# A change to a kernel

A Trainium2 kernel in raw Bass. Each change is traced through the code before it is run; then its result is given, and at the end why.

## The inputs

From the reference program:

~~~python
D_MODEL = 1024
BATCH = 1
SEQ = 256
DEPTH = 1
D_MIX = D_MODEL
N_MIXERS = 4
GROUP_W = D_MIX // N_MIXERS
HEAD_DIM = 64
N_HEADS_GROUP = GROUP_W // HEAD_DIM
QK_SCALE = HEAD_DIM ** -0.5
POOL_WINDOWS = (2, 4, 8, 16)
POOL_CH = GROUP_W // len(POOL_WINDOWS)
MAX_WINDOW = 16
RWKV_DECAY_LORA = 64
RWKV_A_LORA = 64
RWKV_GATE_LORA = 128
RWKV_COLS = 3 * GROUP_W + RWKV_DECAY_LORA + RWKV_A_LORA + RWKV_GATE_LORA
RWKV_GN_EPS = 64e-5
GLA_GATE_LORA = 16
GLA_GATE_TAU = 16.0
GLA_COLS = 4 * GROUP_W + GLA_GATE_LORA
CHUNK = 64
D_IN = GROUP_W + 4 * GROUP_W + RWKV_COLS + GLA_COLS
D_FF = 2816
NORM_EPS = 1e-6
GATE_FLOOR = 1e-30
DEPTH_2 = 2
GRID_W = 64
NA_HEADS = 16
NA_HEAD_DIM = D_MODEL // NA_HEADS
NA_WIN_H = 8
NA_WIN_W = 16
MLA_HEADS = 16
MLA_Q_LORA = D_MODEL // 4
MLA_KV_LORA = D_MODEL // 8
MLA_NOPE = 64
MLA_ROPE = 32
MLA_V = 64
ROPE_THETA = 10000.0
Q_BLOCK = 128
FFN_DIM = 2816
N_EXPERTS = 8
TOP_K = 2
EXPERT_DIM = 1792
_drawn_inputs = setup_inputs
def setup_inputs(seed=0):
    out = dict(first_inputs(seed))
    for name, value in second_inputs(seed + 1).items():
        if name != "x":
            out[name + "_2"] = value
    return out
def setup_inputs(seed=0):
    import zlib
    import numpy as np
    out = dict(_drawn_inputs(seed))
    spreads = {}
    factors = {'pool_b': 6.183,
     'rwkv_k_k': 3.78,
     'rwkv_ln_b': 8.0,
     'na_rpb_2': 4.934,
     'mla_q_norm_2': 8.0,
     'mla_kv_norm_2': 8.0,
     'final_norm_2': 5.563}
    for name, (base, spread) in spreads.items():
        noise = np.random.default_rng([zlib.crc32(name.encode()), seed]).standard_normal(out[name].shape)
        drawn = base * np.exp(spread * noise) if base else spread * noise
        out[name] = __import__('jax').numpy.asarray(drawn.astype(out[name].dtype))
    for name, factor in factors.items():
        out[name] = (out[name] * factor).astype(out[name].dtype)
    return out
~~~

## The kernel

This version passes the check below. Parts that the changes do not touch are left out, as marked.

~~~python
from itertools import zip_longest
from contextlib import ExitStack
import numpy as np
import concourse.bass as bass
from concourse import mybir
F32 = mybir.dt.float32
F32R = mybir.dt.float32r
BF16 = mybir.dt.bfloat16
U32 = mybir.dt.uint32
ALU = mybir.AluOpType
ACT = mybir.ActivationFunctionType
AX_X = mybir.AxisListType.X
P = 128
T = 256
D = 1024
KT = D // P
NB = T // P
CW = 256
CHUNK = KT * CW
FFN_UNITS = 2816 // CW
EXPERTS = 8
EXPERT_UNITS = 1792 // CW
# ... lines 23 to 31 left out
ADA_W = 384
ADA_UNITS = 2 * 6 * D // ADA_W
MODS = 6 * KT
AH = 16
GRID = 64
ROWS = T // GRID
WIN_H, WIN_W = 8, 16
QL, ROPE, QH = 256, 32, 96
EPS = 1e-6
# ... lines 41 to 54 left out
def shape_constants():
# ... lines 56 to 94 left out
    def pack(parts):
        at, where = 0, {}
# ... lines 97 to 101 left out
class Lane:
    def __init__(self, sem):
        self.sem, self.n, self.queue, self.seen = sem, 0, [], {}
    def mark(self):
        return (self.sem, self.n)
    def wait(self, *marks):
        for m in marks:
            if m is None:
                continue
            sem, value = m
            if value > 0 and self.seen.get(sem.name, 0) < value:
                self.seen[sem.name] = value
                self.queue.append(lambda e, s=sem, v=value: e.wait_ge(s, v))
    def step(self, make, *after):
        self.wait(*after)
        self.n += 1
        self.queue.append(lambda e: make(e).then_inc(self.sem, 1))
        return self.mark()
# ... lines 120 to 129 left out
def build_program(nc, a, out):
    (_, MAIN), (_, ATT) = shape_constants()
    stack = ExitStack()
    with stack:
        def sb(name, shape, dt=F32, ctx=stack):
            return ctx.enter_context(nc.sbuf_tensor("sb_" + name, shape, dt))
        def sem(name):
            return stack.enter_context(nc.semaphore(name))
        bank = [stack.enter_context(nc.psum_tensor(f"bank{i}", [P, 512], F32)) for i in range(8)]
        pe, act, dve, pool, sp = (Lane(sem("done_" + n)) for n in ("pe", "act", "dve", "pool", "sp"))
# ... lines 140 to 142 left out
        x = sb("x", [P, NB, D])
        xn = sb("xn", [P, KT, T])
# ... lines 145 to 156 left out
        cst = sb("cst", [P, sum(n for _, n in MAIN.values())])
# ... lines 158 to 164 left out
        def C(name, p0=0, p1=P):
            at, n = MAIN[name]
            return cst[p0:p1, at:at + n]
# ... lines 168 to 170 left out
        def dma(lane, dst, src, name, *after):
            s = sem("in_" + name)
# ... lines 173 to 183 left out
        s_raw = [sem(f"raw_landed{s}") for s in range(3)]
        s_hi = [sem(f"high_ready{s}") for s in range(3)]
        s_lo = [sem(f"low_ready{s}") for s in range(3)]
        s_used = [sem(f"weights_used{s}") for s in range(3)]
# ... lines 188 to 194 left out
        got_x = [dma(sp, x[:, 0, :], a["x"][:, 0, :], "x0")]
# ... lines 196 to 198 left out
        m_eps = [pool.step(lambda e, i=i, v=v: e.memset(epss[:, i:i + 1], v)) for i, v in enumerate((EPS, GN_EPS))]
# ... lines 200 to 205 left out
        def high(e, s, n):
            e.wait_ge(s_raw[s], 16 * n + 16)
            e.wait_ge(s_used[s], n + 1)
            e.activation(whi[s][:, :], raw[s][:, :], ACT.Copy).then_inc(s_hi[s], 1)
# ... lines 210 to 235 left out
        def wtile(s, at):
            return whi[s][:, at:at + P], wlo[s][:, at:at + P]
# ... lines 238 to 247 left out
        def inv_root(dst, src, scale, eps, *after):
            bias = epss[:, 0:1] if eps == EPS else epss[:, 1:2]
            m = act.step(lambda e: e.activation(dst, src, ACT.Sqrt, bias=bias, scale=scale), *after)
            return dve.step(lambda e: e.reciprocal(dst, dst), m)
        def split_xn(m):
            parts = []
            for k in range(0, KT, 2):
                mh = act.step(lambda e, k=k: e.activation(xhi[:, k:k + 2, :], xn[:, k:k + 2, :], ACT.Copy),
                              *(m[k:k + 2] if isinstance(m, list) else (m,)))
                ml = dve.step(lambda e, k=k: e.tensor_tensor(xlo[:, k:k + 2, :], xn[:, k:k + 2, :],
                                                             xhi[:, k:k + 2, :], ALU.subtract), mh)
                parts += [ml, ml]
            return parts
        s_acc, s_sum, s_scaled = sem("accumulated"), sem("residual_added"), sem("gate_applied")
        s_sq, s_part, s_root, s_inv, s_diag = (
# ... lines 263 to 269 stand in the diff
        squares = [h[:, :, :].rearrange("p k t -> p (k t)"), xn[:, 4:6, :].rearrange("p k t -> p (k t)")]
        def root_table(e):
            e.activation(root[:, 0:1], epss[:, 0:1], ACT.Sqrt).then_inc(s_dummy, 1)
        def advance(acc, form, row=None, m_row=None, scale_row=None, m_scale=None, end=False):
            s0, g0, q0, d0, t0 = (tally[n] for n in ("sum", "scaled", "stat", "diag", "table"))
            adds = 0 if form is None else 4
            tally["sum"] += adds + (4 if scale_row is not None else 0)
            tally["scaled"] += 4 if form == "row" else 0
            tally["stat"] += 1
            tally["diag"] += 0 if scale_row is not None else NB
            tables = tally["table"]
            def v_add(e, i):
                b, f = HALVES[i]
                src, dst = bank[i][:, :], halves(x, b, f)
                e.wait_ge(*acc[i])
                if form == "half":
                    e.scalar_tensor_tensor(dst, src, 0.5, dst, ALU.mult, ALU.add).then_inc(s_sum, 1)
                elif form == "plain":
                    e.tensor_tensor(dst, src, dst, ALU.add).then_inc(s_sum, 1)
                else:
                    t = (sq if f else rstd)[:, :, :].rearrange("p k t -> p (k t)")
                    if i == 0:
                        e.wait_ge(*m_row)
                    e.tensor_tensor(t, src, row[:, f * 512:(f + 1) * 512], ALU.mult).then_inc(s_scaled, 1)
                    e.wait_ge(s_scaled, g0 + i + 1)
                    e.tensor_tensor(dst, t, dst, ALU.add).then_inc(s_sum, 1)
            def v_part(e, b):
                e.wait_ge(s_sq, 4 * q0 + 2 * b + 1)
                e.tensor_scalar(part[:, b:b + 1], sums[:, b, 0:1], EPS, None, ALU.add).then_inc(s_part, 1)
            def v_inverse(e, b):
                e.wait_ge(s_root, NB * q0 + b + 1)
                e.reciprocal(root[:, b:b + 1], root[:, b:b + 1]).then_inc(s_inv, 1)
                e.wait_ge(s_inv, NB * q0 + b + 1)
                if scale_row is None:
                    e.tensor_scalar(diag(b), ident, root[:, b:b + 1], None, ALU.mult).then_inc(s_diag, 1)
# ... lines 305 to 323 left out
            def a_square(e, i):
                b, f = HALVES[i]
                if adds:
                    at = i + 1
                    if scale_row is not None and i == 3:
                        at += 2
                    e.wait_ge(s_sum, s0 + at)
                else:
                    e.wait_ge(*acc[i])
                if 4 * q0 + i > 1:
                    e.wait_ge(s_sq, 4 * q0 + i - 1)
                e.activation(squares[f], halves(x, b, f), ACT.Square, scale=1.0 / 32,
                             accum_out=sums[:, b, f:f + 1]).then_inc(s_sq, 1)
            def a_root(e, b):
                e.wait_ge(s_part, NB * q0 + b + 1)
                e.wait_ge(s_sq, 4 * q0 + 2 * b + 2)
                e.activation(root[:, b:b + 1], sums[:, b, 1:2], ACT.Sqrt, bias=part[:, b:b + 1]).then_inc(s_root, 1)
            def act_part(e):
                if tables:
                    e.wait_ge(s_dummy, tables)
                for b in range(NB):
                    a_square(e, 2 * b)
                    a_square(e, 2 * b + 1)
                    a_root(e, b)
            dve.plain(dve_part)
            act.plain(act_part)
            at = s0 + adds
            if scale_row is None:
                return [(s_sum, s0 + i + 1) for i in range(4)] if adds else acc
# ... lines 353 to 361 stand in the diff
                for b in range(NB):
                    e.wait_ge(s_diag, d0 + b + 1)
                    for i in range(4):
                        if b == 0 and i == 2:
                            e.wait_ge(*added[3])
                        for k in (i, i + 4):
                            l = e.matmul(tile(k)[:, b * P:(b + 1) * P], x[:, b, k * P:(k + 1) * P], diag(b),
                                         start=True, stop=True)
                        if b == NB - 1:
                            l.then_inc(s_turned, 1)
            def act_alone(e):
# ... lines 373 to 384 stand in the diff
                        act_at[k // 4](e)
                    if k < 4:
                        e.wait_ge(s_turned, t0 + k + 1)
                    elif not keep:
                        e.wait_ge(s_low, x0 + k - 3)
                    kw = {"scale": gain(k)}
                    if shift is not None:
                        kw["bias"] = shift(k)
                    e.activation((xn if keep else xhi)[:, k, :], tile(k), ACT.Identity, **kw).then_inc(s_xn, 1)
            def dve_part(e):
                for k in range(KT):
                    if k % 4 == 0 and dve_at:
                        dve_at[k // 4](e)
                    e.wait_ge(s_xn, x0 + k + 1)
                    if not keep:
                        e.scalar_tensor_tensor(xlo[:, k, :], tile(k), gain(k), xhi[:, k, :],
                                               ALU.mult, ALU.subtract).then_inc(s_low, 1)
                    else:
                        e.tensor_copy(xhi[:, k, :], xn[:, k, :]).then_inc(s_high, 1)
                        e.wait_ge(s_high, tally_high[0] + k + 1)
                        e.tensor_tensor(xlo[:, k, :], xn[:, k, :], xhi[:, k, :], ALU.subtract).then_inc(s_low, 1)
            if keep == "alone":
# ... lines 407 to 413 stand in the diff
            pe.plain(pe_part)
            act.plain(act_part)
            dve.plain(dve_part)
            return [(s_low, x0 + k + 1) for k in range(KT)]
        def norm(acc, form, gain, shift, keep, act_at=(), dve_at=(), **kw):
            return spread(advance(acc, form, **kw), gain, shift, keep, act_at, dve_at)
        s_silu, s_mult, s_hhi, s_hlo = sem("silu_done"), sem("mult_done"), sem("h_high"), sem("h_low")
        s_ada_raw, s_ada, s_chain, s_adr = sem("ada_landed"), sem("ada_partial"), sem("ada_chain"), sem("ada_summed")
        s_ctmp = sem("h_before_weighting")
        units_before = [0]
        GATE, UP, MODP = bank[4], bank[5], bank[7]
        def ffn(w, n, ada_first, ada_n, parts, following, ada_after=None, weight=None, rolled=False, prelude=None, halved=None,
                also=None):
# ... lines 427 to 439 left out
            acc0 = tally["acc"]
            tally["acc"] += 3
            acc = [(s_acc, acc0 + i + 1) for i in range(3)] + [(s_used[A_], na + n + 2)]
            if following:
# ... lines 444 to 448 left out
                tally["table"] += 1
# ... lines 450 to 457 left out
            def a_hhi(e, j):
# ... lines 459 to 461 left out
                e.activation(hbuf(j)[0][:, :, :], h[:, :, :], ACT.Copy).then_inc(s_hhi, 1)
# ... lines 463 to 482 left out
            def v_ada(e, j, ks):
# ... lines 484 to 488 left out
                for k in ks:
                    if k == 0:
                        l = e.tensor_scalar(ada_acc[:, :], ada_raw[:, 0, :], cact[:, 0:1], None, ALU.mult)
                    else:
                        e.wait_ge(s_chain, g * (KT - 1) + k)
                        l = e.scalar_tensor_tensor(ada_acc[:, :], ada_raw[:, k, :], cact[:, k:k + 1], ada_acc[:, :],
                                                   ALU.mult, ALU.add)
                    l.then_inc(s_ada if k == KT - 1 else s_chain, 1)
            def p_ada(e, j):
                g = ada_first + j
                e.wait_ge(s_ada, g + 1)
                for i in range(ADA_W // P):
                    at = g * (ADA_W // P) + i
                    l = e.matmul(MODP[:, at:at + 1], ada_acc[:, i * P:(i + 1) * P], ones[:, 0:1], start=True, stop=True)
# ... lines 503 to 527 left out
            def p_down(e, j, s, nth, last=False):
# ... lines 529 to 532 left out
                for k in range(2):
                    for i, (b, f) in enumerate(HALVES):
                        cols = slice(k * D + f * 512, k * D + (f + 1) * 512)
# ... lines 536 to 719 left out
        s_out = sem("stored")
        def finish(acc, form, row, m_row, final, m_final):
            added = advance(acc, form, row, m_row, final, m_final)
            def sp_finish(e):
                for i, (b, f) in enumerate(HALVES):
# ... lines 725 to 728 left out
        def fork(flag, m_flag, fits, general):
# ... lines 730 to 734 left out
            counts = dict(tally)
            base = [(l.n, dict(l.seen), l.queue) for l in lanes]
            ways = []
            for way in (fits, general):
                for z, was in zip(counters, kept):
                    z[:] = was
                tally.update(counts)
# ... lines 742 to 745 left out
            for i, (l, (_, _, before)) in enumerate(zip(lanes, base)):
# ... lines 747 to 755 left out
        def gate_rows(wanted):
# ... lines 757 to 759 left out
            def follow(i):
                n = i // 2
                if i % 2 == 0 and n < len(pieces):
                    layer, part_, dst, f = pieces[n]
                    at = part_ * KT + 4 * f
                    made[n] = pool.step(lambda e: e.tensor_tensor(
                        flat.rearrange("p (k c) -> p k c", c=P),
                        ident.rearrange("p (k c) -> p k c", k=1).broadcast_to([P, 4, P]),
                        mod[:, layer, at:at + 4].rearrange("p (k c) -> p k c", c=1).broadcast_to([P, 4, P]),
                        ALU.mult), summed.get(n - 1))
                if i % 2 == 1 and n < len(pieces):
                    summed[n] = pe.step(lambda e: e.matmul(bank[6][:, :], ones, flat, start=True, stop=True),
                                        made[n], kept.get(n - 1))
                if i % 2 == 0 and 0 < n <= len(pieces):
                    _, _, dst, f = pieces[n - 1]
                    kept[n - 1] = act.step(lambda e: e.activation(dst[:, f * 512:(f + 1) * 512], bank[6][:, :],
                                                                  ACT.Copy), summed[n - 1])
# ... lines 777 to 779 left out
        tally["table"] += 1
# ... lines 781 to 785 left out
        s_half = [sem("first_half_" + n) for n in ("landed", "high", "low")]
# ... lines 787 to 791 left out
        def open_high(e, i):
            if i == 0:
                e.wait_ge(s_half[0], 16)
                e.activation(whi[0][:, 0:HALF], raw[0][:, 0:HALF], ACT.Copy).then_inc(s_half[1], 1)
            else:
                e.wait_ge(s_raw[0], 16)
                e.activation(whi[0][:, HALF:], raw[0][:, HALF:], ACT.Copy).then_inc(s_hi[0], 1)
# ... lines 799 to 809 left out
        m = norm([got_x[b] for b, _ in HALVES], None, lambda k: V("norm_ffn1", k), None, False,
# ... lines 811 to 816 left out
        acc = ffn(a["ffn1"], FFN_UNITS, 0, FFN_UNITS, m, chunks["w_in"][:2], halved=s_half[2])
        m = norm(acc, "half", lambda k: V("norm_mix", k), None, True)
        for l in (pe, act, dve, pool):
            l.wait(got_cst)
        acc = token_mixer(env, m)
        m = norm(acc, "plain", lambda k: V("norm_ffn2", k), None, False)
        flat_xn = xn[:, :, :].rearrange("p k t -> p (k t)")
        nf = a["rows"][0:1, :]
        m_nf = dma(pool, flat_xn[:, 0:D], bass.AP(tensor=nf.tensor, offset=nf.offset, ap=[[0, P], [1, D]]),
                   "norm_final", m[-1])
        early = {}
        acc = ffn(a["ffn2"], FFN_UNITS, FFN_UNITS, FFN_UNITS, m, chunks["na_qk"][:2], ada_after=m[-1],
                  also=lambda e, j: early["bias"](e, j))
        def take_mod(layer, pieces):
            b = VEC["b_ada_2"] + layer * MODS
            mt = dve.step(lambda e: e.tensor_tensor(mod[:, layer, :], MODP[:, layer * MODS:(layer + 1) * MODS],
                                                    vec[:, b:b + MODS], ALU.add), (s_adr, pieces))
            for i in (1, 4):
                sl = mod[:, layer, i * KT:(i + 1) * KT]
                mt = dve.step(lambda e, sl=sl: e.tensor_scalar_add(sl, sl, 1.0), mt)
            act.wait(mt)
            dve.wait(mt)
        def M(layer, i):
            return lambda k: mod[:, layer, i * KT + k:i * KT + k + 1]
        take_mod(0, 2 * FFN_UNITS)
        mx = advance(acc, "half", scale_row=flat_xn[:, 0:D], m_scale=m_nf)
        m = norm(mx, None, M(0, 1), M(0, 0), True)
        acc, m_row = neighbourhood(env, early, m)
        m = norm(acc, "row", M(0, 4), M(0, 3), True, row=spare[:, 0:D], m_row=m_row)
        s_kept = sem("second_gate_kept")
        def keep_row(e, m=m):
            e.wait_ge(*m[-1])
            e.activation(flat_xn[:, 0:D], spare[:, D:2 * D], ACT.Copy).then_inc(s_kept, 1)
# ... lines 850 to 856 stand in the diff
        C_, w_moe = turn[0], a["moe"]
        for s, n, src in ((C_, uses[C_], w_moe[0, 2]), (A_, na + 1, w_moe[1, 0]), (B_, nb + 1, w_moe[1, 1])):
            sp.plain(lambda e, s=s, n=n, src=src: load(e, s, n, src))
        with ExitStack() as ctx:
            row = spare[:, 2 * D:3 * D]
            R = router(env, ctx, m_row2, m)
            def dense():
                comb, mc = combination(env, R)
                act.wait(R["low"], (R["gathered"][1], 4))
                dve.wait(R["low"])
                parts = split_xn(m)
                for l in (pe, dve):
                    l.wait(mc)
                acc = ffn(a["moe"], EXPERTS * EXPERT_UNITS, 0, 0, parts, [], rolled=True, weight=lambda j: (
                    comb[:, bass.ds(j // EXPERT_UNITS, 1), :] if not isinstance(j, int) else
                    comb[:, j // EXPERT_UNITS:j // EXPERT_UNITS + 1, :]).broadcast_to([P, 2, T]))
                final = sb("final_row", [P, D], ctx=ctx)
                fr = a["rows"][1:2, :]
                m_final = dma(pool, final[:, :], bass.AP(tensor=fr.tensor, offset=fr.offset, ap=[[0, P], [1, D]]),
                              "final_norm", *scratch_free[0])
                finish(acc, "row", row, m_row2, final[:, :], m_final)
            def sparse():
                acc, final, m_final = dispatched(env, ctx, R, row, m_row2)
                finish(acc, None, None, None, final, m_final)
# ... lines 881 to 888 left out
def token_mixer(env, m_in):
    a, sb, bank, pe, act, dve, pool = (env[n] for n in ("a", "sb", "bank", "pe", "act", "dve", "pool"))
    C, V, ident, ones, dma, meet = (env[n] for n in ("C", "V", "ident", "ones", "dma", "meet"))
    linear, square_sum, inv_root, rstd, y = (env[n] for n in ("linear", "square_sum", "inv_root", "rstd", "xn"))
    with ExitStack() as outer:
# ... lines 894 to 925 left out
        for z in (own["sc"], lent["sc"], *own["qpad"]):
            m_zero = pool.step(lambda e, z=z: e.memset(z, 0.0), m_in[-1])
        rstd3 = two(spare[:, 0:GT * T])
        def evac(c, b, m):
            dst = p[:, 2 * c:2 * c + 2, :]
            src = b[:, :].rearrange("p (k t) -> p k t", k=2)
            if c % 2:
                return act.step(lambda e: e.activation(dst, src, ACT.Copy), m)
            return dve.step(lambda e: e.tensor_copy(dst, src), m)
        em = linear([(w, "channels") for w in env["chunks"]["w_in"]], evac, m_in, env["chunks"]["w_out"][:2])
        for k in range(KT):
            mga = pe.step(lambda e, k=k: e.matmul(bank[3][0:GLA_LORA, 0:T], wga[:, k, :], y[:, k, :],
                                                  start=k == 0, stop=k == KT - 1), w_lora[4], m_in[-1])
        mga = act.step(lambda e: e.activation(ga[:, :], bank[3][0:GLA_LORA, 0:T], ACT.Copy), mga)
# ... lines 940 to 958 left out
        def AC(o, i, f, *after, bias=None, scale=None):
            kw = {}
            if bias is not None:
                kw["bias"] = bias
            if scale is not None:
                kw["scale"] = scale
# ... lines 965 to 974 left out
        def gated_attention(bufs, banks, q, k, g, vt, dst, *after):
            cumg, ex, qpad, sc, tok = (bufs[n] for n in ("cumg", "ex", "qpad", "sc", "tok"))
            b_sc, b_out = banks[0:2], banks[2]
            mb = [dve.step(lambda e, i=i: e.tensor_tensor_scan(
                cumg[:, i, :], unit[:, :], g[:, i, :], 0.0, ALU.mult, ALU.add), *after) for i in range(GT)]
# ... lines 980 to 985 left out
            def decay(n):
# ... lines 987 to 998 left out
                m3 = AC(e_, e_, ACT.Exp, m1, m2)
# ... lines 1000 to 1006 left out
            def pairs(n):
                w, qz = levels[n], qpad[n % 2]
                lhs, *wait = ready[n]
                for ti in range(GT):
                    bk = bank[b_sc[ti]]
                    for blk in range(NB if w < P else 1):
                        tb = blk if w < P else 1
                        m = MM(bk[:, blk * T:(blk + 1) * T], lhs[:, ti * T + blk * P:ti * T + (blk + 1) * P],
                               qz[:, :, ti, tb * P:(tb + 1) * P], True, True, *wait, copied.get(n - 1))
# ... lines 1016 to 1049 left out
        def ln_floor(dst, src, tmp, *after):
# ... lines 1051 to 1053 left out
            m3 = AC(dst, src, ACT.Ln, m2)
# ... lines 1055 to 1090 left out
        def gla():
# ... lines 1092 to 1095 left out
            m3 = STT(tmp2, gate2, -1.0, gate2, ALU.mult, ALU.min, m2)
# ... lines 1097 to 1118 left out
        with ExitStack() as c3:
# ... lines 1120 to 1146 left out
            for i in range(8):
                m3 = STT(rw[:, i, :], sh[:, i, :], V("rwkv_mu", i), rw[:, i, :], ALU.mult, ALU.add, m1, m2)
# ... lines 1149 to 1226 left out
            outs = {}
            def bc(z, n):
                return z.rearrange("p (n t) -> p n t", n=1).broadcast_to([P, n, P])
            def tile_stages(ti):
# ... lines 1231 to 1238 left out
                for blk in range(NB):
# ... lines 1240 to 1243 left out
                    for hh in range(2):
                        m3 = MM(bc_[:, hh * P:(hh + 1) * P], qr[:, ti, 0, hh, ts], bp[:, ti, ts], True, True, free[2])
# ... lines 1246 to 1262 left out
                for n, (hh, blk) in enumerate(probs):
                    mr1 = act.step(lambda e, n=n, blk=blk, hh=hh: e.activation(yy[:, n, 0:HD], kkt[:, blk, tc(hh)],
                                                                             ACT.Copy), m_it)
                zs = bank[6][:, ti * T:(ti + 1) * T].rearrange("p (n v) -> p n v", v=HD)
                mr = act.step(lambda e: e.activation(yy[:, :, HD:P], zs, ACT.Copy), mz, m_it)
                outs["z"] = mr
                yield
                for w in (2, 4, 8, 16, 32):
                    for n in range(4):
                        mx = MM(ba[:, n * P:(n + 1) * P], akt[:, n, :], inv[:, n, :], True, True, ml, m_i, *free)
                    if w < 32:
                        ml = TT(pool, akt, abt, bc(C(f"level{2 * w}"), 4), ALU.mult, mx)
                    mx = AC(xx, n4(ba), ACT.Copy, mx, m_it, m_i)
                    yield
                    for n in range(4):
                        mb_ = MM(bc_[:, n * P:(n + 1) * P], xx[:, n, :], invt[:, n, :], True, True, mx, m_it)
# ... lines 1279 to 1288 left out
                for n, (hh, blk) in enumerate(probs):
# ... lines 1290 to 1293 left out
                for hh in range(2):
                    mqq = TT(dve, qq[hs(hh)], bb_[hs(hh), 0:T], qr[hs(hh), ti, 1, hh, :], ALU.add, mq_)
                mo_ = AC(oo[:, ti, :], bc_[:, 0:T], ACT.Copy, mo_)
# ... lines 1297 to 1308 left out
                for c in range(NCH - 1):
                    for hh in range(2):
                        e0 = c * RCHUNK + RCHUNK - 1
                        m3_ = STT(mc_[hs(hh), c, :], ident[hs(hh), hh * HD:(hh + 1) * HD],
                                  wi[hs(hh), ti, e0:e0 + 1], ba[hs(hh), c * HD:(c + 1) * HD],
                                  ALU.mult, ALU.add, m2)
# ... lines 1315 to 1317 left out
                for c in (1, 2):
# ... lines 1319 to 1321 left out
                    ms_ = TT(dve, st[:, c + 1, :], ba[:, c * HD:(c + 1) * HD], st[:, c + 1, :], ALU.add, mm_)
# ... lines 1323 to 1327 left out
                outs[ti] = TT(dve, oo[:, ti, RCHUNK:], bb_[:, RCHUNK:T], oo[:, ti, RCHUNK:], ALU.add, mo_, mm_)
            for _ in zip_longest(tile_stages(0), tile_stages(1)):
                pass
            assert len(outs) == 3
# ... lines 1332 to 1334 left out
            for i in range(GT):
                m = TS(dve, p[:, i, :], bank[1][:, i * T:(i + 1) * T], V("pool_b", i), V("pool_scale", i),
                       ALU.add, ALU.mult, m)
            for i in range(GT):
                m1 = MM(bank[0][:, i * T:(i + 1) * T], C("headsum"), oo[:, i, :], True, True)
            m1 = STT(oo[:, :, :], bank[0][:, :].rearrange("p (k t) -> p k t", k=2), -1.0 / HD, oo[:, :, :],
                     ALU.mult, ALU.add, m1)
            mr = head_rstd(rstd[:, :, :], oo[:, :, :], tmp[:, :, :], 6, 1.0 / HD, GN_EPS, m1)
            for i in range(GT):
                m1 = STT(oo[:, i, :], oo[:, i, :], V("rwkv_ln_w", i), rstd[:, i, :], ALU.mult, ALU.mult, mr)
                m1 = STT(oo[:, i, :], oo[:, i, :], V("rwkv_ln_b", i), r[:, i, :], ALU.add, ALU.add, m1)
# ... lines 1346 to 1348 left out
        for j, t0 in enumerate((0, 2, 10, 18)):
            m = dve.step(lambda e, j=j, t0=t0: e.tensor_copy(y[:, 2 * j:2 * j + 2, :], p[:, t0:t0 + 2, :]))
# ... lines 1351 to 1354 left out
    step, n = ap.ap[-1]
    return bass.AP(tensor=ap.tensor, offset=ap.offset + step * (n - 1), ap=[*ap.ap[:-1], [-step, n]])
def attend(env, ctx, tag, scores, values, scale, bias, m_ready, follow, mask=None, order=None):
    sb, bank, pe, act, dve, pool = (env[n] for n in ("sb", "bank", "pe", "act", "dve", "pool"))
    ident, y = env["ident"], env["xn"]
    s = [env["h"], env["sil"], sb(f"s2_{tag}", [P, NB, T], ctx=ctx)]
    pt = [env["rstd"], sb(f"pt_{tag}", [P, NB, T], ctx=ctx)]
    mx = sb(f"mx_{tag}", [P, AH, 4], ctx=ctx)
    m_exp, m_nrm, m_pv, m_tr, m_out = {}, {}, {}, {}, {}
    m_sread, m_tread = {}, {}
    def softmax(i):
        sb_, bk = s[i % 3], bank[i % 2]
        for q in range(NB):
            if mask is not None:
                pe.step(lambda e, q=q: e.matmul(bk[:, q * T:(q + 1) * T], *mask(i), start=True, stop=False),
                        *m_ready, m_sread.get(i - 2))
            m = pe.step(lambda e, q=q: e.matmul(bk[:, q * T:(q + 1) * T], *scores(i, q), start=mask is None, stop=True),
                        *m_ready, m_sread.get(i - 2))
        if bias is not None:
            for q in range(NB):
                m1 = dve.step(lambda e, q=q: e.tensor_tensor_reduce(
                    sb_[:, q, :], bk[:, q * T:(q + 1) * T], bias[:, q, i, :], 1.0, -3e38, ALU.add, ALU.max,
                    mx[:, i, q:q + 1]), m, m_tr.get(i - 3))
            src = sb_[:, :, :]
        else:
            src = bk[:, :].rearrange("p (q t) -> p q t", q=NB)
            m1 = dve.step(lambda e: e.reduce_max(mx[:, i, 0:2], src, AX_X), m)
# ... lines 1382 to 1396 stand in the diff
        for kb in range(NB):
            for q in range(NB):
                m = pe.step(lambda e, kb=kb, q=q: e.transpose(bk[:, kb * T + q * P:kb * T + (q + 1) * P],
                                                              s[i % 3][:, q, kb * P:(kb + 1) * P], ident),
                            m_nrm[i], m_tread.get(i - 2))
        m_tr[i] = m
        m_tread[i] = dve.step(lambda e: e.tensor_copy(pt[i % 2][:, :, :], bk[:, :].rearrange("p (k q) -> p k q", k=NB)),
                              m, m_pv.get(i - 2))
    def weigh(i):
        hp, bk = i % 2 * HD, bank[4 + i // 2 % 2]
        for kb in range(NB):
            m = pe.step(lambda e, kb=kb: e.matmul(bk[hp:hp + HD, 0:T], values(i, kb), pt[i % 2][:, kb, :],
                                                  start=kb == 0, stop=kb == NB - 1), m_tread[i], m_out.get(i // 2 - 2))
        m_pv[i] = m
        if i % 2:
            dst, src = y[:, i // 2, :], bk[:, 0:T]
# ... lines 1413 to 1425 stand in the diff
    a, sb, bank, act, dve, pool = (env[n] for n in ("a", "sb", "bank", "act", "dve", "pool"))
    dma, meet, linear = (env[n] for n in ("dma", "meet", "linear"))
    assert ROWS <= WIN_H
    (_, _), (_, att) = shape_constants()
    with ExitStack() as ctx:
        marks = env["scratch_free"][0]
        q = sb("na_q", [P, 8, T], ctx=ctx)
        k = sb("na_k", [P, 8, T], ctx=ctx)
        v = sb("na_v", [P, NB, D], ctx=ctx)
        bias = sb("na_bias", [P, NB, AH, ROWS, GRID], ctx=ctx)
        win = sb("na_win", [P, P + T], ctx=ctx)
        mask = sb("na_mask", [P, P + T], BF16, ctx=ctx)
        got_bias = env["sem"]("in_bias")
        def load_bias(e, j):
# ... lines 1440 to 1442 left out
            if j % 2 and j < 8:
                q4 = j // 2
                e.dma_start(bias[:, q4 // 2, q4 % 2 * 8:q4 % 2 * 8 + 8, :, :],
                            a["na_bias"][:, q4 // 2, q4 % 2 * 8:q4 % 2 * 8 + 8, :, :]).then_inc(got_bias, 16)
        early["bias"] = load_bias
        at = att["window"][0]
        got_win = dma(pool, win[:, :], a["att"][:, at:at + P + T], "window", *marks)
# ... lines 1450 to 1458 left out
        def evac_v(c, b, m):
            dst = v[:, :, c * CW:(c + 1) * CW]
            return act.step(lambda e: e.activation(dst, b[:, :].rearrange("p (b n) -> p b n", b=NB), ACT.Copy), m)
        ch = env["chunks"]
        m1 = linear([(w, "channels") for w in ch["na_qk"]] + [(w, "tokens") for w in ch["na_v"]],
                    lambda c, b, m: evac_qk(c, b, m) if c < 8 else evac_v(c - 8, b, m), m_in, ch["na_o"][:2])
# ... lines 1465 to 1469 left out
        follow, kept = env["gate_rows"]([(0, 2, spare[:, 0:D]), (0, 5, spare[:, D:2 * D])])
        m = attend(env, ctx, "na", scores, lambda i, kb: v[:, kb, i * HD:(i + 1) * HD], 1.0,
                   bias[:, :, :, :, :].rearrange("p b h r c -> p b h (r c)"), [*m1, m_b, m_mask], follow, lambda i: (mask[i % 2 * HD:i % 2 * HD + HD, 0:P], mask[i % 2 * HD:i % 2 * HD + HD, P:P + T]),
# ... lines 1473 to 1476 left out
def latent(env, m_in):
    a, sb, bank, pe, act, dve, pool = (env[n] for n in ("a", "sb", "bank", "pe", "act", "dve", "pool"))
    dma, meet, linear, V, y = (env[n] for n in ("dma", "meet", "linear", "V", "xn"))
    square_sum, inv_root, rstd = (env[n] for n in ("square_sum", "inv_root", "rstd"))
    (_, _), (_, att) = shape_constants()
    with ExitStack() as ctx:
        marks = env["scratch_free"][0]
        lat = sb("lat", [P, 3, T], ctx=ctx)
        kr = sb("kr", [P, T], ctx=ctx)
        tab = sb("tab", [P, sum(n for _, n in att.values())], ctx=ctx)
        wukv = sb("wukv", [P, AH * 2 * HD], ctx=ctx)
        v = sb("mla_v", [P, NB, D], ctx=ctx)
        wuq = env["ada_raw"][:, :, :].rearrange("p k n -> p (k n)").rearrange("p (k n) -> p k n", k=2)
        def A(name, n=None, p0=0, p1=P):
            at, w = att[name]
            return tab[p0:p1, at:at + (n or w)]
        rp = slice(HD, QH)
        with ExitStack() as c1:
            wd = sb("wd", [P, KT, QL + P + ROPE], ctx=c1)
# ... lines 1496 to 1511 stand in the diff
        ms = square_sum(lambda k_: lat[:, k_, :], 2, bank[3][:, 0:T], m1)
        mr = inv_root(rstd[:, 0, :], bank[3][:, 0:T], 1.0 / QL, EPS, ms)
        for i in range(2):
            m_cq = dve.step(lambda e, i=i: e.scalar_tensor_tensor(lat[:, i, :], lat[:, i, :], V("mla_q_norm_2", i),
                                                                  rstd[:, 0, :], ALU.mult, ALU.mult), mr)
        ms = square_sum(lambda k_: lat[:, 2, :], 1, bank[3][:, T:2 * T], m2, mr)
        mr = inv_root(rstd[:, 1, :], bank[3][:, T:2 * T], 1.0 / P, EPS, ms)
        m_ckv = dve.step(lambda e: e.scalar_tensor_tensor(lat[:, 2, :], lat[:, 2, :], V("mla_kv_norm_2"),
                                                          rstd[:, 1, :], ALU.mult, ALU.mult), mr)
        q = sb("mla_q", [P, AH, T], ctx=ctx)
        k = sb("mla_k", [P, AH, T], ctx=ctx)
        m_pad = [pool.step(lambda e, z=z: e.memset(z[QH:P, :, :], 0.0)) for z in (q, k)]
        pe.step(lambda e: e.matmul(bank[2][0:QH, 0:T], A("place", QH, 0, ROPE), kr[0:ROPE, :], start=True, stop=True), m3)
        m = pe.step(lambda e: e.matmul(bank[2][0:QH, T:2 * T], A("placeturn", QH, 0, ROPE), kr[0:ROPE, :],
                                       start=True, stop=True))
        m1 = dve.step(lambda e: e.tensor_tensor(kr[rp, :], bank[2][rp, 0:T], A("cos", None, HD, QH), ALU.mult), m)
        m2 = dve.step(lambda e: e.tensor_tensor(k[rp, 0, :], bank[2][rp, T:2 * T], A("sin", None, HD, QH), ALU.mult), m)
        m1 = dve.step(lambda e: e.tensor_tensor(kr[rp, :], kr[rp, :], k[rp, 0, :], ALU.add), m1, m2)
# ... lines 1530 to 1532 left out
        for b in range(NB):
            for hf in range(2):
                bk = bank[4 + hf]
                m = pe.step(lambda e, b=b, hf=hf, bk=bk: e.matmul(
                    bk[:, :], lat[:, 2, b * P:(b + 1) * P], vcols[:, 8 * hf:8 * hf + 8, HD:2 * HD],
                    start=True, stop=True), m_ckv, *prev)
                m_v = act.step(lambda e, b=b, hf=hf, bk=bk: e.activation(v[:, b, hf * 512:(hf + 1) * 512], bk[:, :],
                                                                         ACT.Copy), m)
# ... lines 1541 to 1546 left out
        for i in range(AH // 2):
            kb, qb, tb = bank[0 + i % 2], bank[2 + i % 2], bank[4 + i % 2]
            for j in range(2):
                hh = 2 * i + j
                m = pe.step(lambda e, hh=hh, j=j, kb=kb: e.matmul(
                    kb[0:HD, j * T:(j + 1) * T], vcols[:, hh, 0:HD], lat[:, 2, :], start=True, stop=True), mk_.get(i - 2))
            mk_[i] = act.step(lambda e, i=i, kb=kb: e.activation(
                k[0:HD, 2 * i:2 * i + 2, :], kb[0:HD, :].rearrange("p (h t) -> p h t", h=2), ACT.Copy), m)
            for j in range(2):
                hh = 2 * i + j
                for kt in range(2):
                    m = pe.step(lambda e, hh=hh, j=j, kt=kt, qb=qb: e.matmul(
                        qb[0:QH, j * T:(j + 1) * T], wuq[:, kt, hh * QH:(hh + 1) * QH], lat[:, kt, :],
                        start=kt == 0, stop=kt == 1), m_cq, mq_.get(i - 2))
            qs = q[:, 2 * i:2 * i + 2, :]
            mq_[i] = act.step(lambda e, qs=qs, qb=qb: e.activation(
                qs[0:QH], qb[0:QH, :].rearrange("p (h t) -> p h t", h=2), ACT.Copy), m)
            m = pe.step(lambda e, qs=qs, tb=tb: e.matmul(tb[0:QH, :], A("turn", QH), qs,
                                                         start=True, stop=True), mq_[i], mt_.get(i - 2))
            two = lambda z: z.rearrange("p (n t) -> p n t", n=1).broadcast_to([ROPE, 2, T])
            m_kr = pool.step(lambda e, i=i: e.tensor_copy(k[rp, 2 * i:2 * i + 2, :],
                                                          kr[rp, :].rearrange("p (n t) -> p n t", n=1)
                                                          .broadcast_to([ROPE, 2, T])), m_krot)
            m1 = pool.step(lambda e, qs=qs: e.tensor_tensor(qs[rp], qs[rp], two(A("cos", None, HD, QH)), ALU.mult), m)
            m2 = dve.step(lambda e, tb=tb, i=i: e.tensor_tensor(
                env["h"][rp, :, :], tb[rp, :].rearrange("p (h t) -> p h t", h=2), two(A("sin", None, HD, QH)),
                ALU.mult), m, mt_.get(i - 1))
            mt_[i] = dve.step(lambda e, qs=qs: e.tensor_tensor(qs[rp], qs[rp], env["h"][rp, :, :], ALU.add), m1, m2)
        meet()
        spare = env["spare"]
        follow, kept = env["gate_rows"]([(1, 2, spare[:, 0:D]), (1, 5, spare[:, 2 * D:3 * D])])
# ... lines 1578 to 1582 left out
def router(env, ctx, m_row, parts):
    a, sb, sem, bank, pe, act, dve, pool = (env[n] for n in ("a", "sb", "sem", "bank", "pe", "act", "dve", "pool"))
    dma, C, ident, ones, xn, xhi, xlo = (env[n] for n in ("dma", "C", "ident", "ones", "xn", "xhi", "xlo"))
# ... lines 1586 to 1604 left out
    (r_logit, r_turned, r_taken, r_pos, r_total, r_exp, r_high, r_plain, r_low, r_scr, r_less, r_rank, r_pick, r_flag,
     r_ghi, r_glo) = (sem("router_" + n) for n in (
        "logits", "turned", "taken", "positions", "totals", "exp", "high", "plain", "low", "tables", "less", "ranks",
        "picks", "flag", "gathered_high", "gathered_low"))
    got = dma(pool, wr[:, :, :], a["router"], "router", *marks)
    def pe_route(e):
        e.wait_ge(*got)
        for n, k in enumerate((0, 4, 2, 6, 1, 5, 3, 7)):
            e.wait_ge(*parts[k])
            for b in range(NB):
                l = e.matmul(LOGITS[:, b * E:(b + 1) * E], xn[:, k, b * P:(b + 1) * P], wr[:, k, :],
                             start=n == 0 and b == 0, stop=n == KT - 1, skip_group_check=True)
        l.then_inc(r_logit, 1)
        for i, (b, q) in enumerate(TURNS):
            for kk in range(4):
                l = e.transpose(bank[i][:, kk * P:(kk + 1) * P], xn[:, 4 * q + kk, b * P:(b + 1) * P], ident)
            l.then_inc(r_turned, 1)
        before = C("triangle")
# ... lines 1623 to 1633 left out
        for part, count in enumerate((r_ghi, r_glo)):
# ... lines 1635 to 1647 left out
    def act_route(e):
        e.activation(scr[:, :], env["epss"][:, 0:1], ACT.Exp).then_inc(r_scr, 1)
        e.wait_ge(r_less, 1)
        e.activation(pr[:, :, :], pr[:, :, :], ACT.Exp).then_inc(r_exp, 1)
        for i, (b, q) in enumerate(TURNS):
            e.wait_ge(r_turned, i + 1)
            e.activation(xt[0][:, b, q * 512:(q + 1) * 512], bank[i][:, :], ACT.Copy).then_inc(r_high, 1)
            e.activation(plain[i], bank[i][:, :], ACT.Copy).then_inc(r_plain, 1)
# ... lines 1656 to 1663 left out
    src = logit[:, :, :]
# ... lines 1665 to 1668 left out
    m2 = TT(eq[:, :, :, :], other, own, ALU.is_equal, m)
# ... lines 1670 to 1672 left out
    m1 = TT(gt[:, :, :, :], other, own, ALU.is_gt)
    m2 = TT(eq[:, :, :, :], eq[:, :, :, :], first, ALU.mult, m2)
# ... lines 1675 to 1694 left out
    m2 = TT(pos[:, :, :], POS.rearrange("p (b e) -> p b e", b=NB), tk[:, :, :], ALU.mult, (r_pos, 1))
    dve.wait(m2)
    dve.plain(lambda e: picks(e, (0, 1)))
    m1 = dve.step(lambda e: e.reduce_max(full[:, 0:1], TOTAL, AX_X), (r_total, 1))
    m1 = dve.step(lambda e: e.tensor_scalar(full[:, 1:2], full[:, 0:1], float(SLOTS), None, ALU.is_gt), m1)
# ... lines 1700 to 1708 left out
    bank, pe, dve, ident = (env[n] for n in ("bank", "pe", "dve", "ident"))
# ... lines 1710 to 1721 left out
def dispatched(env, ctx, R, row, m_row):
    a, sb, bank, pe, act, dve, sp = (env[n] for n in ("a", "sb", "bank", "pe", "act", "dve", "sp"))
    sem, ident, x, xn, spare = (env[n] for n in ("sem", "ident", "x", "xn", "spare"))
# ... lines 1725 to 1750 left out
    s_ring = [sem(f"moe_landed{r}") for r in range(NR)]
    m_hi, m_lo, m_used = (sem("moe_weights_" + n) for n in ("high", "low", "used"))
    early = {2: (s_raw[A_], 16 * na + 32), 3: (s_raw[B_], 16 * nb + 32), 4: (s_raw[C_], 16 * nc_ + 16)}
    n_silu, n_mult, n_ht, n_hhi, n_hlo = (sem("moe_" + n) for n in ("silu", "mult", "turned", "high", "low"))
    n_gath, n_xhi, n_xlo, n_scat, n_add = (
        sem("moe_" + n) for n in ("gathered", "slots_high", "slots_low", "scattered", "added"))
    n_acc, n_y32, n_yhi, n_ylo, n_kt, n_keys = (
        sem("moe_" + n) for n in ("accumulated", "outcome", "outcome_high", "outcome_low", "keys_turned", "keys_ready"))
    s_final = sem("final_landed")
# ... lines 1760 to 1772 left out
    def high(e, c):
        if c < LAST:
# ... lines 1775 to 1779 left out
            e.activation(highs[c % 4][:, :], ring[(c - 2) % NR], ACT.Copy).then_inc(m_hi, 1)
# ... lines 1781 to 1865 left out
    def a_keys(e, ex):
# ... lines 1867 to 1870 left out
        e.activation(share[:, :], KEYS[:, T:T + 1], ACT.Copy).then_inc(n_keys, 1)
# ... lines 1872 to 1889 left out
    def a_hhi(e, j):
# ... lines 1891 to 1893 left out
        e.activation(hhi2[:, j % 2, :], HT[:, 0:2 * P], ACT.Copy).then_inc(n_hhi, 1)
# ... lines 1895 to 1904 left out
    def a_slots(e, pp, r):
        e.wait_ge(n_gath, 4 * (pp - 1) + r + 1)
        for part, count in ((0, n_xhi), (1, n_xlo)):
            src = bank[5 + part][:, :].rearrange("p (k e t) -> p e k t", k=2, e=2)
            at = 2 * pp % 3
            if at < 2:
                e.activation(xg[part][:, at:at + 2, 2 * r:2 * r + 2, :], src, ACT.Copy).then_inc(count, 1)
            else:
                e.activation(xg[part][:, 2, 2 * r:2 * r + 2, :], src[:, 0], ACT.Copy)
                e.activation(xg[part][:, 0, 2 * r:2 * r + 2, :], src[:, 1], ACT.Copy).then_inc(count, 1)
# ... lines 1915 to 1928 left out
    def a_yhi(e, ex):
        for f in range(2):
# ... lines 1931 to 1933 left out
            e.activation(yhi[:, f * 512:(f + 1) * 512], y32[f], ACT.Copy).then_inc(n_yhi, 1)
# ... lines 1935 to 1939 left out
    def v_add(e, ex, pieces):
        for i in pieces:
# ... lines 1942 to 1944 left out
            e.tensor_tensor(xs, SC(ex, i)[:, :], xs, ALU.add).then_inc(n_add, 1)
# ... lines 1946 to 1949 left out
    def sp_moe(e):
# ... lines 1951 to 1956 left out
        e.dma_start(spare[:, 0:D], bass.AP(tensor=fr.tensor, offset=fr.offset, ap=[[0, P], [1, D]])).then_inc(s_final, 16)
    def act_moe(e):
        for r in range(4):
            dst, src = first_slots(r, 0)
            e.wait_ge(r_ghi, r + 1)
            e.activation(dst, src, ACT.Copy).then_inc(n_xhi, 1)
# ... lines 1963 to 2040 left out
    dve.wait(m_row)
# ... lines 2042 to 2103 left out
~~~

## The check

Each version is built for the chip and then run in the instruction-level simulator with its race detector on. The run must end, and the outputs must be finite and agree with the reference within bounds. A version can fail by a data race, a semaphore race, a deadlock, NaN or inf, wrong values, a read of memory that it has not written, or a refusal by the build. The simulator fills memory that was never written with NaN and refuses most reads of bytes that still belong to an earlier tile. The race detector takes semaphore waits and drains, with what follows from them, as order. Queue order serves between TensorE's matmuls and transposes, except in the row-tile case below; on another engine it does not order a compute instruction's write after an earlier compute instruction's read, whatever the distance. It also counts as data races, when nothing orders them, two engines on one PSUM bank and 32-partition quadrant, reads included; two matmuls from different row tiles of one tiling mode into one bank and quadrant; and two Pool instructions in which different Q7 cores both read or both write the same 16 partitions, the cores being counted from each operand's start partition. A wait on an engine's compute instruction covers its earlier compute instructions. Most reads of SBUF or PSUM bytes last written under another tensor's name are refused, padding included.

## Change 1, to the kernel above

~~~diff
--- before.py
+++ after.py
@@ -263,7 +263,8 @@
             sem("x_" + n) for n in ("squared", "sum_started", "root", "inverse_root", "diagonal"))
         s_turned, s_xn, s_high, s_low = (sem("xn_" + n) for n in ("turned", "scaled", "high", "low"))
         s_dummy = sem("root_table")
-        tally = {"acc": 0, "sum": 0, "scaled": 0, "stat": 0, "diag": 0, "turned": 0, "xn": 0, "table": 0}
+        s_half_act, s_half_dve = sem("xn_by_act"), sem("xn_by_dve")
+        tally = {"acc": 0, "sum": 0, "scaled": 0, "stat": 0, "diag": 0, "turned": 0, "xn": 0, "table": 0, "alone": 0}
         HALVES = [(b, f) for b in range(NB) for f in range(2)]
         halves = lambda z, b, f: z[:, b, f * 512:(f + 1) * 512]
         diag = lambda b: sil[:, b, 0:P]
@@ -353,9 +354,9 @@
             return [(s_sum, v) for v in ((s0 + 4, s0 + 5) if adds else (s0 + 1, s0 + 2))] + \
                    [(s_sum, v) for v in ((s0 + 7, s0 + 8) if adds else (s0 + 3, s0 + 4))]
         def spread(added, gain, shift, keep, act_at=(), dve_at=()):
-            d0, t0, x0 = tally["diag"] - NB, tally["turned"], tally["xn"]
+            d0, t0, x0, h0 = tally["diag"] - NB, tally["turned"], tally["xn"], tally["alone"]
             tally["turned"] += KT // 2
-            tally["xn"] += KT
+            tally["alone" if keep == "alone" else "xn"] += KT // 2 if keep == "alone" else KT
             def tile(k):
                 return bank[k % 4][:, k // 4 * T:(k // 4 + 1) * T]
             def pe_part(e):
@@ -373,12 +374,12 @@
                 for i in range(2):
                     e.wait_ge(s_turned, t0 + i + 1)
                     for k in (i, i + 4):
-                        e.activation(xn[:, k, :], tile(k), ACT.Identity, scale=gain(k), bias=shift(k)).then_inc(s_xn, 1)
+                        e.activation(xn[:, k, :], tile(k), ACT.Identity, scale=gain(k), bias=shift(k)).then_inc(s_half_act, 1)
             def dve_alone(e):
                 for i in range(2):
                     e.wait_ge(s_turned, t0 + i + 3)
                     for k in (i + 2, i + 6):
-                        e.tensor_scalar(xn[:, k, :], tile(k), gain(k), shift(k), ALU.mult, ALU.add).then_inc(s_low, 1)
+                        e.tensor_scalar(xn[:, k, :], tile(k), gain(k), shift(k), ALU.mult, ALU.add).then_inc(s_half_dve, 1)
             def act_part(e):
                 for k in range(KT):
                     if k % 4 == 0 and act_at:
@@ -407,7 +408,7 @@
                 pe.plain(pe_part)
                 act.plain(act_alone)
                 dve.plain(dve_alone)
-                return [((s_xn, s_low)[k % 4 // 2], x0 + 2 * (k % 2) + k // 4 + 1) for k in range(KT)]
+                return [((s_half_act, s_half_dve)[k % 4 // 2], h0 + 2 * (k % 2) + k // 4 + 1) for k in range(KT)]
             tally_high = [tally.get("high", 0)]
             if keep:
                 tally["high"] = tally_high[0] + KT
@@ -850,7 +851,7 @@
         acc = ffn(a["ffn3"], FFN_UNITS, 2 * FFN_UNITS, ADA_UNITS - 2 * FFN_UNITS, m, chunks["mla_o"][:2],
                   ada_after=(s_kept, 1), prelude=keep_row)
         take_mod(1, ADA_UNITS)
-        m = norm(acc, "row", M(1, 1), M(1, 0), True, row=flat_xn[:, 0:D], m_row=(s_kept, 1))
+        m = norm(acc, "row", M(1, 1), M(1, 0), "alone", row=flat_xn[:, 0:D], m_row=(s_kept, 1))
         acc, m_row, m_row2 = latent(env, m)
         m = norm(acc, "row", M(1, 4), M(1, 3), "alone", row=spare[:, 0:D], m_row=m_row)
         (A_, na, _), (B_, nb, _) = split_ahead
@@ -1382,15 +1383,16 @@
         m1 = dve.step(lambda e: e.tensor_scalar(mx[:, i, 0:2], mx[:, i, 0:2], -scale, None, ALU.mult), m1)
         m_sread[i] = m1
         for q in range(NB):
-            m2 = act.step(lambda e, q=q: e.activation(sb_[:, q, :], src[:, q, :], ACT.Exp, bias=mx[:, i, q:q + 1],
-                                                      scale=scale, accum_out=mx[:, i, 2 + q:3 + q]),
-                          m1, m_tr.get(i - 3))
+            m_exp[i] = act.step(lambda e, q=q: e.activation(sb_[:, q, :], src[:, q, :], ACT.Exp, bias=mx[:, i, q:q + 1],
+                                                            scale=scale, accum_out=mx[:, i, 2 + q:3 + q]),
+                                m1, m_tr.get(i - 3))
         if bias is None:
-            m_sread[i] = m2
-        m3 = dve.step(lambda e: e.reciprocal(mx[:, i, 2:4], mx[:, i, 2:4]), m2)
+            m_sread[i] = m_exp[i]
+    def normalised(i):
+        m3 = dve.step(lambda e: e.reciprocal(mx[:, i, 2:4], mx[:, i, 2:4]), m_exp[i])
         for q in range(NB):
-            m3 = pool.step(lambda e, q=q: e.tensor_scalar(sb_[:, q, :], sb_[:, q, :], mx[:, i, 2 + q:3 + q], None,
-                                                          ALU.mult), m3)
+            m3 = pool.step(lambda e, q=q: e.tensor_scalar(s[i % 3][:, q, :], s[i % 3][:, q, :], mx[:, i, 2 + q:3 + q],
+                                                          None, ALU.mult), m3)
         m_nrm[i] = m3
     def transposed(i):
         bk = bank[2 + i % 2]
@@ -1413,13 +1415,15 @@
             if order is not None:
                 dst, src = order(dst), src.rearrange("p (r c) -> p r c", c=GRID)
             m_out[i // 2] = act.step(lambda e: e.activation(dst, src, ACT.Copy), m)
-    for i in range(AH + 2):
+    for i in range(AH + 3):
         if i < AH:
             softmax(i)
         if 0 <= i - 1 < AH:
-            transposed(i - 1)
+            normalised(i - 1)
         if 0 <= i - 2 < AH:
-            weigh(i - 2)
+            transposed(i - 2)
+        if 0 <= i - 3 < AH:
+            weigh(i - 3)
         follow(i)
     return [m_out[i] for i in range(AH // 2)]
 def neighbourhood(env, early, m_in):
@@ -1496,16 +1500,16 @@
             gd = dma(pool, wd[:, :, :], a["mla_down"], "down", *marks)
             got = [dma(pool, tab[:, :], a["att"], "tab"), dma(pool, wukv[:, :], a["mla_ukv"], "ukv"),
                    dma(pool, wuq, a["mla_uq"], "uq", (env["s_ada"], ADA_UNITS), m_in[-1])]
-            outs = [(bank[0][:, 0:T], 0, P), (bank[0][:, T:2 * T], P, P), (bank[1][:, 0:T], 2 * P, P),
-                    (bank[2][0:ROPE, 0:T], 3 * P, ROPE)]
+            outs = [(bank[4][:, 0:T], 0, P), (bank[4][:, T:2 * T], P, P), (bank[5][:, 0:T], 2 * P, P),
+                    (bank[6][0:ROPE, 0:T], 3 * P, ROPE)]
             for o, at, n in outs:
-                for k_ in range(KT):
-                    m = pe.step(lambda e, o=o, at=at, n=n, k_=k_: e.matmul(
-                        o, wd[:, k_, at:at + n], y[:, k_, :], start=k_ == 0, stop=k_ == KT - 1), gd, m_in[-1])
-            m1 = act.step(lambda e: e.activation(lat[:, 0:2, :], bank[0][:, :].rearrange("p (k t) -> p k t", k=2),
+                for n_, k_ in enumerate((0, 4, 2, 6, 1, 5, 3, 7)):
+                    m = pe.step(lambda e, o=o, at=at, n=n, k_=k_, n_=n_: e.matmul(
+                        o, wd[:, k_, at:at + n], y[:, k_, :], start=n_ == 0, stop=n_ == KT - 1), gd, m_in[k_])
+            m1 = act.step(lambda e: e.activation(lat[:, 0:2, :], bank[4][:, :].rearrange("p (k t) -> p k t", k=2),
                                                  ACT.Copy), m)
-            m2 = act.step(lambda e: e.activation(lat[:, 2, :], bank[1][:, 0:T], ACT.Copy), m)
-            m3 = dve.step(lambda e: e.tensor_copy(kr[0:ROPE, :], bank[2][0:ROPE, 0:T]), m)
+            m2 = act.step(lambda e: e.activation(lat[:, 2, :], bank[5][:, 0:T], ACT.Copy), m)
+            m3 = dve.step(lambda e: e.tensor_copy(kr[0:ROPE, :], bank[6][0:ROPE, 0:T]), m)
             meet()
         for l in (pe, dve, act, pool):
             l.wait(*got)
~~~

### Trace

1. Hunks in order.
 - Semaphores `s_half_act`, `s_half_dve` and tally key `"alone"` are added.
 - `spread` takes `h0` and advances either `"alone"` by 4 or `"xn"` by 8.
 - `act_alone`/`dve_alone` increment the new semaphores instead of `s_xn`/`s_low`.
 - The returned marks use `h0` and the new semaphores.
 - The norm before `latent` goes from `True` to `"alone"`, with its row in `flat_xn[:, 0:D]`.
 - `attend`: the reciprocal and Pool multiply move to `normalised(i)`; the loop runs to `AH + 3`, with transpose at lag 2 and weigh at lag 3.
 - `latent`: down projection goes from banks 0,1,2 to 4,5,6, with k order 0,4,2,6,1,5,3,7 and a wait on `m_in[k_]`.

2. Mark values, formula `h0 + 2 * (k % 2) + k // 4 + 1`. ACT set: k=0→1, k=4→2, k=1→3, k=5→4. `act_alone` issues i=0: 0,4; i=1: 1,5, so increments 1..4 match. DVE set: k=2→1, 6→2, 3→3, 7→4; `dve_alone` issues 2,6,3,7. Match. First use h0=0, second (before the router) h0=4, giving 5..8. Each semaphore has one incrementing engine and is never cleared, so no wait can be met by another increment.

3. Why new semaphores? The old alone form added 4 to `s_xn` and 4 to `s_low` while the tally moved by 8. With two alone norms the second would have waited for 9 or more after only 4 increments. The new tally moves by 4, equal to the increments per semaphore. `tally["turned"]` still moves by 4 and PE still gives 4 `s_turned` increments. No norm after `latent` uses x0-based counts; the only one left is alone. `fork` copies `dict(tally)`, so the new key travels with it.

4. Does writing xn destroy the row while it is read? `flat_xn[:, 0:D]` is xn k=0..3. DVE reads it in `v_add` as `row`, increments `s_scaled`, then does `e.wait_ge(s_scaled, g0 + i + 1)` for each i=0..3. So its own later writes to xn[2], xn[3] come behind a completion wait. ACT writes xn[0] after `s_turned` t0+1; that increment sits in PE's b=1 pass after `s_diag` d0+2, which DVE issues after the adds. A wait on a compute instruction covers that engine's earlier compute instructions. Closed for both engines.

5. The squares scratch `xn[:, 4:6]` is written by ACT. `a_root` waits on `s_sq` up to `4*q0 + 2*b + 2`, so ACT's writes of xn[4], xn[5] follow a wait covering the squares. DVE writes 6 and 7, untouched by the squares. `sums` and `root` are unaffected.

6. DVE now reads `M(1,1)`, `M(1,0)` as pointer scalars. `take_mod` ends in `dve.wait(mt)` and `act.wait(mt)`, so `mod` is complete. Both scalars are fp32 `[P,1]`, as the Trainium skill (VectorE scalar operands) asks of two scalars sharing a dtype. The input is one PSUM tensor and the output SBUF.

7. xn readers in `latent`. PE's first output waits k by k: act1, act2, dve1, dve2, act3, act4, dve3, dve4. `Lane.seen` is per semaphore name and each sequence is ascending, so no wait is wrongly skipped and later outputs inherit all. `start=n_ == 0` holds at k=0 and `stop` at k=7; n_ is bound as a default. Four accumulation groups run one after another: bank 4's second group clears bits after the first is closed and keeps its data, as the PSUM page describes.

8. `m_in[-1]` is now DVE only and does not cover ACT's xn writes. Its remaining printed user is the `"uq"` load into `ada_raw`, which also waits `(s_ada, ADA_UNITS)`; DVE reads the `"ada"` loads there. It does not touch xn. The `"tab"` and `"ukv"` loads into scratch are queued behind `marks`. Closed.

9. xhi/xlo are no longer produced by this norm. The printed down projection reads only `y` = xn and `wd`. The body of `project` is left out; its input here would be attention output in y, so the norm's split was not that data either.

10. PSUM at the projection. The norm leaves tiles in banks 0..3, ACT reading 0,1 and DVE 2,3. PE may start k=0 while ACT reads bank 1 and DVE banks 2,3; the destinations are now banks 4,5,6, so no bank is shared. Earlier users of 4 and 5 are GATE and UP in ffn3; of 6, ACT's gate-row copies. PE's `s_diag` wait covers DVE's earlier reads, and the first `s_half_act` wait covers ACT's earlier reads. MODP is bank 7, untouched.

11. Afterwards: ACT copies banks 4 and 5, DVE copies `bank[6][0:ROPE, 0:T]`, all after the last `m`. `bank[6]` rows 0..31 are written by the fourth group (n=32). Next PE use of bank 2 (`"place"`) waits `m3`; the earlier tile readers of bank 2 are DVE, already covered by `s_half_dve` 4. Bank 3 (`square_sum`) likewise. Banks 0 and 1 in the head loop: ACT's tile reads are covered by `s_half_act` 4. Banks 4 and 5 in the v products wait `m_ckv`, which descends from `mr` and a square sum given `m2`; m2 is ACT's later copy and covers m1. Bank 6 in `follow` comes after PE's `m3` wait. Closed.

12. `attend`, first trips. i=0: softmax(0). i=1: softmax(1), normalised(0) using `m_exp[0]`. i=2: softmax(2), normalised(1), transposed(0) using `m_nrm[0]`. i=3: softmax(3) writes s[0] and waits `m_tr.get(0)`, set at i=2. Middle, i=9: softmax(9) writes s[0] and waits m_tr[6], emitted at i=8; normalised(8) uses s[2], transposed(7) s[1]. Three slots suffice exactly. Last: i=16 normalised(15), i=17 transposed(15), i=18 weigh(15). All 16 heads finish.

13. Does any `.get` return None too late? transposed(n-2) wants m_pv(n-4); weigh(n-4) is emitted at trip n-1. It wants m_tread(n-4), also present. softmax wants m_sread(n-2), present. m_out(i//2-2) is older still. With `bias is None`, `m_sread[i] = m_exp[i]` is ACT's second exp, which waits for DVE's max, so both bank readers are covered.

14. mx and s ordering: the reciprocal waits for the q=1 exp, covering q=0; Pool's first multiply waits for the reciprocal, its second for the first; the transposes wait for the second. The new lambda names `s[i % 3]` with i the function's parameter, so there is no late-binding slip.

15. Could queues lock? On trip n PE holds scores(n), transposes(n-2), weigh(n-3). Transposes(n-2) need Pool(n-2), which needs the reciprocal queued on DVE in trip n-1. DVE's reciprocal(n-1) needs exp(n-1), from trip n-1's softmax. Every dependence points to an earlier emission, so no cycle. `follow(18)` in `gate_rows` has n=9, past the pieces (four 512-column halves), and does nothing.

16. After the router's norm, `parts[k]` in `pe_route` is waited k by k in the matching order, and `split_xn(m)` takes `m[k:k+2]`: (0,1) act 5 and 7, (2,3) dve 5 and 7. Right for each pair. Two more semaphores leave no sign of reaching the 256 on the core, of which some are reserved, though the total cannot be formed from the printed lines.

17. No fault found. The riskiest access is DVE and ACT overwriting xn where the gate row lay; `e.wait_ge(s_scaled, g0 + i + 1)` with the `s_diag`/`s_turned` chain closes it. Residual doubt lies in the omitted `project`, `meet` and `prev` lines. The forecast is that the version passes.

Verdict before the run: it passes the check (chance of passing: 90 in 100).

### Result

The version passed the check. It also gave the right result on a Trainium2 chip.

## Why change 1 passed

A near version failed with a data race:

~~~text
PsumBankConflict: PSUM bank conflict (core 0): PE WRITE(bank0) and the earlier Activation READ(bank0) both use PSUM bank 0, partitions 0-31, and nothing orders them: the earlier instruction is Activation instruction #424 and engine PE is only synchronized with Activation instructions through #423.
Prior Instruction I-1931 : ACT Activation out=[dt.float32@sb_xn_set+1024:[[2048, 128], [1, 256]]] in=[dt.float32@bank0_set+256:[[512, 128], [1, 256]], dt.float32@sb_mod_set+52:[[96, 128], [1, 1]], dt.float32@sb_mod_set+60:[[96, 128], [1, 1]], 0] func=ActivationFunctionType.Identity  update:S[xn_by_act]++1
[cut]
~~~

From that version to this one:

~~~diff
--- before.py
+++ after.py
@@ -1501,14 +1501,14 @@
             got = [dma(pool, tab[:, :], a["att"], "tab"), dma(pool, wukv[:, :], a["mla_ukv"], "ukv"),
                    dma(pool, wuq, a["mla_uq"], "uq", (env["s_ada"], ADA_UNITS), m_in[-1])]
-            outs = [(bank[0][:, 0:T], 0, P), (bank[0][:, T:2 * T], P, P), (bank[1][:, 0:T], 2 * P, P),
-                    (bank[2][0:ROPE, 0:T], 3 * P, ROPE)]
+            outs = [(bank[4][:, 0:T], 0, P), (bank[4][:, T:2 * T], P, P), (bank[5][:, 0:T], 2 * P, P),
+                    (bank[6][0:ROPE, 0:T], 3 * P, ROPE)]
             for o, at, n in outs:
-                for k_ in range(KT):
-                    m = pe.step(lambda e, o=o, at=at, n=n, k_=k_: e.matmul(
-                        o, wd[:, k_, at:at + n], y[:, k_, :], start=k_ == 0, stop=k_ == KT - 1), gd, m_in[k_])
-            m1 = act.step(lambda e: e.activation(lat[:, 0:2, :], bank[0][:, :].rearrange("p (k t) -> p k t", k=2),
+                for n_, k_ in enumerate((0, 4, 2, 6, 1, 5, 3, 7)):
+                    m = pe.step(lambda e, o=o, at=at, n=n, k_=k_, n_=n_: e.matmul(
+                        o, wd[:, k_, at:at + n], y[:, k_, :], start=n_ == 0, stop=n_ == KT - 1), gd, m_in[k_])
+            m1 = act.step(lambda e: e.activation(lat[:, 0:2, :], bank[4][:, :].rearrange("p (k t) -> p k t", k=2),
                                                  ACT.Copy), m)
-            m2 = act.step(lambda e: e.activation(lat[:, 2, :], bank[1][:, 0:T], ACT.Copy), m)
-            m3 = dve.step(lambda e: e.tensor_copy(kr[0:ROPE, :], bank[2][0:ROPE, 0:T]), m)
+            m2 = act.step(lambda e: e.activation(lat[:, 2, :], bank[5][:, 0:T], ACT.Copy), m)
+            m3 = dve.step(lambda e: e.tensor_copy(kr[0:ROPE, :], bank[6][0:ROPE, 0:T]), m)
             meet()
         for l in (pe, dve, act, pool):
~~~

The riskiest place is the first down-projection matmul, which now waits for only one of the norm's marks, besides the load `gd`. `act_alone` handles k=0, 4, 1, 5, so `m_in[0]` is `s_half_act` at 1 and covers only the read of `tile(0)`. `tile(4)` is `bank[0]` columns 256 to 511 and may still be in flight.

The near version kept `bank[0][:, 0:T]` as the first output. The message names a PE write to bank0 against an Activation read at `bank0_set+256` that writes `sb_xn_set+1024`. That is k=4, instruction #424, with PE synchronized only through #423. Disjoint columns do not help: the message and the PSUM page both judge by bank and 32-partition quadrant, and the page states that such an overlap raises `PSUM_COLLISION` on the chip.

The new order 0, 4, 2, ... alone would not cure this, because its first matmul still waits only for k=0. The outputs in `bank[4]`, `bank[5]` and `bank[6]` do: the norm's tiles use only banks 0 to 3. PE returns to those banks after its waits have reached 4 on both `s_half_act` and `s_half_dve`, which cover all eight tile reads. In the kernel before the change, every matmul waited for `m_in[-1]`, the last `s_low`, which follows all tile reads.

The trace in hindsight. The forecast was right. Step 10 decided it: the projection's destinations are apart from the tile banks. One statement there is false by omission: "PE may start k=0 while ACT reads bank 1 and DVE banks 2,3". After the first `s_half_act` increment ACT's next read is k=4, in bank 0, the exact pair of the near failure. Step 17 therefore ranked the gate-row overwrite as riskiest, although the near run broke at the bank. The counts in steps 2, 7, 12 and 16 recount correctly. Step 9 guessed at the input of `project`; steps 10 and 11 leaned on left-out ffn, `square_sum` and `prev` lines. The pass settles the doubts about `project`, `meet` and `prev` for the checker.

To carry over. When a wait on a whole producer stage is split into per-tile marks, check that the consumer's output bank is not one from which that stage still reads another tile; a mark for k=0 does not cover k=4 in the same bank.
